# A change to a kernel

A Trainium2 kernel in Tile for eight cores. Each change is traced through the code before it is run; then its result is given, and at the end why.

## The inputs

From the reference program:

~~~python
D_MODEL = 1024
BATCH = 1
SEQ = 512
DEPTH = 1
CTX_LEN = 256
GRID_W = 64
NORM_EPS = 1e-6
A_GROUPS = 8
A_WIDTH = 1024
A_GW = A_WIDTH // A_GROUPS
A_CHUNK = 128
B_HEADS = 8
B_HEAD_DIM = 128
B_WIDTH = B_HEADS * B_HEAD_DIM
B_CHUNK = 64
SHORT_CONV = 3
D_FF = 2816
FFN_CONV = 3
OFF_K = 0
OFF_V = OFF_K + B_WIDTH
OFF_BA = OFF_V + B_WIDTH
OFF_Q = OFF_BA + 4 * B_HEADS
OFF_Z = OFF_Q + B_WIDTH
OFF_U = OFF_Z + B_WIDTH
OFF_AV = OFF_U + A_WIDTH
OFF_GA = OFF_AV + A_WIDTH
OFF_GB = OFF_GA + D_MODEL
IN_COLS = OFF_GB + D_MODEL
STATE_COLS = OFF_Q
kernel_name = 'hybrid_gmlp_gdn_dit_block'
_first_inputs = setup_float32
_narrow_inputs = setup_float32
~~~

The reference program's inputs, by name, type and shape, before any split over the cores:

~~~text
x: bfloat16 [1, 512, 1024]
c: bfloat16 [1, 1024]
ctx: bfloat16 [1, 256, 1024]
c_ctx: bfloat16 [1024]
w_mod: bfloat16 [1, 1024, 6144]
b_mod: bfloat16 [1, 6144]
norm1_g: bfloat16 [1, 1024]
w_in: bfloat16 [1, 1024, 8224]
conv_qkv: bfloat16 [1, 3, 3072]
a_log: bfloat16 [1, 2, 8]
dt_bias: bfloat16 [1, 2, 8]
onorm_g: bfloat16 [1, 128]
w_proj_b: bfloat16 [1, 1024, 1024]
a_ln_g: bfloat16 [1, 1024]
a_ln_b: bfloat16 [1, 1024]
a_ws: bfloat16 [1, 8, 128, 128]
a_bs: bfloat16 [1, 8, 128]
w_proj_a: bfloat16 [1, 1024, 1024]
w_out: bfloat16 [1, 1024, 1024]
norm2_g: bfloat16 [1, 1024]
w_up: bfloat16 [1, 1024, 5632]
ffn_conv_w: bfloat16 [1, 3, 2816]
ffn_conv_b: bfloat16 [1, 2816]
w_down: bfloat16 [1, 2816, 1024]
final_g: bfloat16 [1024]
~~~

## The kernel

This version passes the check below. Parts that the changes do not touch are left out, as marked.

~~~python
import numpy as np
import ml_dtypes
from concourse import mybir
import concourse.bass as bass
BF = mybir.dt.bfloat16
F32 = mybir.dt.float32
I32 = mybir.dt.int32
I16 = mybir.dt.int16
ALU = mybir.AluOpType
AF = mybir.ActivationFunctionType
G8 = [list(range(8))]
EPS = 1e-6
D = 1024
NB = 1056 + 1024
OFF_K, OFF_V, OFF_BA, OFF_Q = 0, 1024, 2048, 2080
OFF_Z, OFF_U, OFF_AV, OFF_GA = 3104, 4128, 5152, 6176
A8 = ("core_a", "core_b", "hbm")
LEVELS = [1, 2, 4, 8, 16, 32, 64]
def input_shard_spec():
    return {
        "x": (None, A8, None),
        "ctx": (None, A8, None),
# ... lines 23 to 32 left out
def _const_table():
# ... lines 34 to 38 left out
    def add(name, m):
        nonlocal pos
        cols[name] = (pos, pos + m.shape[1])
        pos += m.shape[1]
        mats.append(m.astype(np.float32))
    add("id", p == f)
    add("ones", np.ones((128, 128)))
    add("tf", p <= f)
    add("tb", p >= f)
# ... lines 48 to 51 left out
    for s in LEVELS:
        lo = np.array([b * 2 * s + t for b in range(64 // s) for t in range(s)])
        hi = lo + s
        i = np.arange(128)[:, None]
        add(f"mf{s}", np.where((i // (2 * s) == lo[None] // (2 * s)) & (i % (2 * s) >= s), 1.0, 0.0))
        add(f"mb{s}", np.where((i // (2 * s) == hi[None] // (2 * s)) & (i % (2 * s) < s), 1.0, 0.0))
    return np.concatenate(mats, 1).astype(ml_dtypes.bfloat16), cols
def kernel(tc, ins, outs):
    nc = tc.nc
    V, S, T, P = nc.vector, nc.scalar, nc.tensor, nc.gpsimd
# ... lines 62 to 69 left out
    def bank(name, shape, dt=F32, tag="b"):
        return ps.tile(shape, dt, name=name, tag=tag, bufs={"b": 5, "f": 2, "a": 1}[tag])
    cur = [eb]
    def tile(name, shape, dt=BF, pool=None, tag=None):
        return (pool or cur[0]).tile(shape, dt, name=name, **({"tag": tag, "bufs": 1} if tag else {}))
# ... lines 75 to 77 left out
    def C(name):
        a, b = ccol[name]
        return cst[:, a:b]
# ... lines 81 to 88 left out
    def rows(eng, t, r0, ap, n=128):
        k = ap.shape[-1] // n
        eng.dma_start(out=t[r0 : r0 + k, 0:n], in_=ap.rearrange("o (k p) -> (o k) p", p=n))
    xin = tile("xin", [96, D])
    wm1 = tile("wm1", [128, 8, 256], tag="wm1")
    nc.sync.dma_start(out=xin[0:64, :], in_=ins["x"][0])
    rows(nc.scalar, prm, 0, ins["c"])
    rows(nc.scalar, prm, 8, ins["c_ctx"].rearrange("(o d) -> o d", o=1))
    nc.scalar.dma_start(out=cst[:, 0:256], in_=ctab[:, 0:256])
    nc.sync.dma_start(out=xin[64:96, :], in_=ins["ctx"][0])
    nc.sync.dma_start(out=wm1[:], in_=w_mod[:, bass.ds(pid * 256, 256)].rearrange("(k p) f -> p k f", p=128))
    rows(nc.scalar, prn, 0, ins["norm1_g"])
    S.activation(one1[:], one1[:], AF.Tanh)
# ... lines 102 to 109 left out
    def wslice(name, off, n=128):
        t = tile(name, [128, 8, n], tag=name)
        d = nc.sync.dma_start(out=t[:], in_=w_in[:, bass.ds(pid * n + off, n)].rearrange("(k p) f -> p k f", p=128))
        return t, d
    wk, _ = wslice("wk", OFF_K)
    later = []
    wba = tile("wba", [128, 8, 32])
    later.append(nc.sync.dma_start(out=wba[:], in_=w_in[:, OFF_BA : OFF_BA + 32].rearrange("(k p) f -> p k f", p=128)))
    wq, d = wslice("wq", OFF_Q)
    later.append(d)
# ... lines 120 to 126 left out
    for j in range(2):
        later.append(nc.sync.dma_start(out=wg[:, :, 128 * j : 128 * j + 128], in_=w_in[:, bass.ds(pid * 128 + (OFF_GA + 1024 * j), 128)].rearrange("(k p) f -> p k f", p=128)))
    wz, d = wslice("wz", OFF_Z)
    later.append(d)
    def ld(eng, out_, in_):
        later.append(eng.dma_start(out=out_, in_=in_))
    aw = tile("aw", [128, 128])
    ld(nc.sync, aw[:], ins["a_ws"][0, 0])
    absr = tile("absr", [1, 128])
    ld(nc.sync, absr[:], ins["a_bs"][0])
    ld(nc.sync, prb[20:21, :], ins["a_ln_g"][:, :])
    lnb = tile("lnb", [128, 128])
    ld(nc.sync, lnb[:], ins["a_ln_b"].broadcast_to([128, 128]))
    ong = tile("ong", [128, 128])
    ld(nc.sync, ong[:], ins["onorm_g"].broadcast_to([128, 128]))
    wm2 = tile("wm2", [128, 8, 512])
    ld(nc.sync, wm2[:], w_mod[:, bass.ds(pid * 512 + 2048, 512)].rearrange("(k p) f -> p k f", p=128))
    ffp = tile("ffp", [4, 384])
    V.memset(ffp[:], 0.0)
    ld(nc.sync, ffp[0:3, 0:352], ins["ffn_conv_w"][0])
    ld(nc.sync, ffp[3:4, 0:352], ins["ffn_conv_b"][:, :])
    r8 = lambda ap: ap.rearrange("o (k p) -> (o k) p", p=128)
    ld(nc.sync, prb[0:8, :], r8(ins["norm2_g"]))
    ld(nc.sync, prb[8:16, :], r8(ins["final_g"].rearrange("(o d) -> o d", o=1)))
    ld(nc.sync, prb[16:20, :], r8(b_mod[:, bass.ds(pid * 512 + 2048, 512)]))
    def big(name, src, k, n, pool=None):
        t = tile(name, [128, k, n], pool=pool)
        for h in range(0, k, 2):
            later.append(nc.sync.dma_start(out=t[:, h : h + 2, :], in_=src[h * 128 : (h + 2) * 128, :].rearrange("(k p) f -> p k f", p=128)))
        return t
    wpa = big("wpa", ins["w_proj_a"][0], 8, 1024, sb)
# ... lines 158 to 163 left out
    lsg = tile("lsg", [128, 8, 8], F32, pool=sb)
    gag = [tile(f"gag{j}", [128, 8, 64], pool=sb) for j in range(2)]
    usg = tile("usg", [128, 8, 64], pool=sb)
    og = tile("og", [128, 8, 64], pool=sb)
    allout = [xg, cg, m1g, m2g, lsg, *gag, usg, og]
    ccx = [None, None]
    def open_cc(stack, tiles):
        ccx[0] = stack.enter_context(tc.collective(replica_groups=G8, shared_outs=[t[:] for t in tiles], sems=len(tiles)))
        ccx[1] = iter(ccx[0].sems)
    es2 = ExitStack()
    open_cc(es2, allout)
    def gather(dst, src, pat="R p f -> S p R f", rearr=False):
        cc = ccx[0]
        sem = next(ccx[1])
        inc = cc.remote_dma_broadcast_einops(dst, src, remote_sem=sem, **{"rearrange" if rearr else "repeat": pat})
        cc.wait_inc(sem, inc, acquire=[dst])
    def order(i_, j_, cls=mybir.DependencyClass.NoSync):
        tc.add_manual_dep(i_.ins, j_.ins.name, mybir.DependencyInfo(cls, mybir.DependencyReason.DATA), reason="order")
        return i_
    def nosync(i_, j_):
        return order(i_, j_)
    def sync(i_, j_):
        return order(i_, j_, mybir.DependencyClass.Sync)
    def warm(n, after):
        p = bank("warm", [128, 512], F32, "f")
        for _ in range(n):
            after = nosync(T.matmul(p[:], C("id"), cst[:, 0:512], start=True, stop=True), after)
        return after
    def rsqrt(x, shape, name):
        y = tile(name + "_y", shape, F32)
        t = tile(name + "_t", shape, F32)
        V.tensor_scalar(t[:].bitcast(I32), x.bitcast(I32), 1, None, ALU.logical_shift_right)
        V.tensor_scalar(y[:].bitcast(I32), t[:].bitcast(I32), -1, 0x5F3759DF, ALU.mult, ALU.add)
        for _ in range(2):
            V.scalar_tensor_tensor(t[:], x, -0.5, y[:], ALU.mult, ALU.mult)
            V.tensor_tensor(t[:], t[:], y[:], ALU.mult)
            V.scalar_tensor_tensor(y[:], t[:], 1.5, y[:], ALU.add, ALU.mult)
        return y
    pws = {}
    for nm_, e_ in (("m", -0.5), ("p", 0.5)):
        t_ = tile("pw" + nm_, [128, 1], F32, pool=sb)
        V.memset(t_[:], e_)
        pws[e_] = t_
    def power(x, shape, name, e, op0=None, s0=0.0):
        y = tile(name, shape, F32)
        if op0 is not None:
            P.tensor_scalar(y[:], x, s0, None, op0)
            x = y[:]
        return y, P.tensor_tensor(y[:], x, pws[e][0 : shape[0], 0:1].broadcast_to(shape), ALU.pow)
    sqj = tile("sqj", [96, D], tag="sqj")
    ssa = tile("ssa", [96, 2], F32)
    sq_i = S.activation(sqj[:, 0:512], xin[:, 0:512], AF.Square, accum_out=ssa[:, 0:1])
    V.tensor_tensor_reduce(sqj[:, 512:1024], xin[:, 512:1024], xin[:, 512:1024], 1.0, D * EPS, ALU.mult, ALU.add, ssa[:, 1:2])
    Yt = [[tile(f"Y{d}{l}", [128, 6, 128], pool=sb, tag=f"Y{d}{l}") for l in range(6)] for d in range(2)]
    yz = [(l, d) for l in range(6) for d in range(2)]
# ... lines 219 to 225 left out
    th = tile("cth", [128, 16], F32)
    nosync(S.activation(th[:], pT[:, 0:16], AF.Tanh, scale=0.5), sq_i)
    V.scalar_tensor_tensor(th[:], th[:], 1.0, pT[:, 0:16], ALU.add, ALU.mult)
    cT = tile("cT", [128, 8, 2], pool=sb)
    cT_i = V.tensor_scalar(cT[:].rearrange("p k v -> p v k"), th[:].rearrange("p (v k) -> p v k", v=2), 0.5, None, ALU.mult)
    ssx = tile("ssx", [96, 1], F32)
    ssx_i = nosync(V.tensor_scalar(ssx[:], ssa[:, 0:1], ssa[:, 1:2], 1.0 / D, ALU.add, ALU.mult), cT_i)
    rsx, rsx_i = power(ssx[:], [96, 1], "rsx", -0.5)
    nosync(rsx_i, zero_i)
    xn = tile("xn", [96, D], tag="xn")
    xn_i = V.tensor_scalar(xn[:, 0:512], xin[:, 0:512], rsx[:], None, ALU.mult)
    xn2_i = S.activation(xn[:, 512:1024], xin[:, 512:1024], AF.Copy, scale=rsx[:])
    m1p = bank("m1p", [128, 2, 2])
    for j in range(2):
        for k in range(8):
            m1_i = T.matmul(m1p[:, j, :], wm1[:, k, j * 128 : (j + 1) * 128], cT[:, k, :], start=k == 0, stop=k == 7)
    pnp = bank("pnp", [128, 10], BF)
    nosync(T.transpose(pnp[:], prn[:, :], cst[0:10, 0:10]), m1_i)
    pN = tile("pN", [128, 10], F32)
    nosync(V.tensor_copy(pN[:], pnp[:]), xn_i)
    n1T, b1T = pN[:, 0:8], pN[:, 8:10]
    m1s = tile("m1s", [128, 2, 2], F32)
    V.tensor_tensor(m1s[:], m1p[:], b1T.unsqueeze(2).broadcast_to([128, 2, 2]), ALU.add)
    fl = lambda t: t[:].rearrange("p a b -> p (a b)")
    fl3 = lambda t: t[:].rearrange("p r a b -> p r (a b)")
    gather(m1g[:], fl(m1s))
    cxp = bank("cxp", [128, 8, 32], BF)
    for k in range(8):
# ... lines 254 to 266 left out
    V.tensor_tensor(cts[:], ctf[:], bc(m1v[:, 0:8, 1:2], 32), ALU.add)
    gather(fl3(cg), fl(cts))
    gate = None
    for k in range(8):
        if k % 2:
            ins_ = V.tensor_scalar(xts[:, k, :], xtp[k % 2][:, k // 2, :], A1[:, k, 0:1], m1v[:, k, 0:1], ALU.mult, ALU.add)
        else:
            ins_ = S.activation(xts[:, k, :], xtp[k % 2][:, k // 2, :], AF.Identity, scale=A1[:, k, 0:1], bias=m1v[:, k, 0:1])
        pgate = ins_
    gather(fl3(xg), fl(xts))
    def pg(i_):
        tc.add_manual_dep(i_.ins, pgate.ins.name, mybir.DependencyInfo(mybir.DependencyClass.Sync, mybir.DependencyReason.DATA), reason="keep the queue free")
        return i_
    def tok_mm(outf, h, nt, w, after=None):
        for t in range(nt):
            for k in range(8):
                i_ = T.matmul(outf(t), h[:, k, 128 * t : 128 * t + 128], w[:, k, :], start=k == 0, stop=k == 7)
                if after is not None:
                    order(i_, after)
        return i_
    pe = [None]
    def pe_order(i_):
        if pe[0] is not None:
            order(i_, pe[0])
        pe[0] = i_
        return i_
    def mm(o, l, r, start, stop):
        return pe_order(T.matmul(o, l, r, start=start, stop=stop))
    def tr(o, i_):
        return pe_order(T.transpose(o, i_, C("id")))
    fills = []
    def fill(n):
        for _ in range(min(n, len(fills))):
            fills.pop(0)()
    hx = tile("hx", [128, 8, 512])
    hc = tile("hc", [128, 8, 256])
    for k in range(8):
        hc_i = P.tensor_copy(hc[:, k, :].rearrange("p (r f) -> p r f", r=8), cg[:, :, k, :])
        hg_i = hc_i if k == 0 else hg_i
    for d in later:
        sync(d, hg_i)
    wbs = tile("wbs", [128, 8, 4])
    wbs_i = pg(P.tensor_copy(wbs[:].unsqueeze(3), wba[:].rearrange("p k (c h) -> p k c h", h=8)[:, :, :, bass.ds(pid, 1)]))
    nosync(wbs_i, hc_i)
    for l, d in yz[4:]:
        nosync(zero(l, d), wbs_i)
    for k in range(8):
        hx_i = V.tensor_copy(hx[:, k, :].rearrange("p (r f) -> p r f", r=8), xg[:, :, k, :])
# ... lines 315 to 317 left out
    def proj_c(w, h, n, tag):
        st = {}
        def go(k):
            if k == 0:
                st["p"] = bank("pj", [128, n], F32, tag)
            mm(st["p"][:].rearrange("p (r f) -> p r f", r=8), w[:, k, :], h[:, :, k, :], k == 0, k == 7)
            if k == 7:
                st["r"] = eb.tile([128, n], BF, name="cvr", tag=f"cvr{n}", bufs=2)
                st["i"] = S.activation(st["r"][:], st["p"][:], AF.Copy)
        return st, [lambda k=k: go(k) for k in range(8)]
    def conv_c(st, wi, n, dst, tag, after=None):
        s2 = {}
        def go(k):
# ... lines 331 to 338 left out
            else:
                mm(y[:, 0 : n - 1], dg[:, 3 * wi + 2, :], r[:, 1:n], False, True)
                u = eb.tile([128, n], BF, name="cvu", tag=f"cvu{n}", bufs=2)
                t_ = s2["t"] = S.activation(u[:], y[:], AF.Tanh, scale=0.5)
                if after is not None:
                    nosync(t_, after[0])
                s2["v"] = V.scalar_tensor_tensor(dst, u[:], 1.0, y[:], ALU.add, ALU.mult)
        return s2, [lambda k=k: go(k) for k in range(3)]
    def run(ts):
        for t_ in ts:
            t_()
    def toks(src, n, nm, tag, evac):
        st = {}
        def go(t):
            if t == 0:
                st["tp"] = bank("tp" + nm, [128, n, 128], BF, tag)
            tr(st["tp"][:, t, :], src[:, t * 128 : (t + 1) * 128])
            if t == n - 1:
                evac(st["tp"])
        return [lambda t=t: go(t) for t in range(n)]
    def proj_tm(w, tag, st):
        def go(t, k):
            if t == 0 and k == 0:
                st["p"] = bank("pt", [128, 4, 128], F32, tag)
            st["i"] = mm(st["p"][:, t, :], hx[:, k, 128 * t : 128 * t + 128], w[:, k, :], k == 0, k == 7)
        return [lambda t=t, k=k: go(t, k) for t in range(4) for k in range(8)]
    def proj_cm(w, j0, tag, done):
        st = {}
        def go(b, k):
            if b == 0 and k == 0:
                st["p"] = bank("pu", [128, 512], F32, tag)
            mm(st["p"][:, 256 * b : 256 * b + 256].rearrange("p (r f) -> p r f", r=4), w[:, k, j0 : j0 + 128], xg[:, 4 * b : 4 * b + 4, k, :], k == 0, k == 7)
            if b == 1 and k == 7:
                done(st["p"])
        return [lambda b=b, k=k: go(b, k) for b in range(2) for k in range(8)]
# ... lines 374 to 383 left out
    for i in range(9):
        i_ = V.tensor_scalar(dg[:, i, :], C("id"), cvT[:, i // 3, i % 3 : i % 3 + 1], None, ALU.mult)
        if i > 2:
            order(i_, hx_i)
# ... lines 388 to 397 left out
    for t in range(6):
        for k in range(8):
            src = hc[:, k, 128 * t : 128 * t + 128] if t < 2 else hx[:, k, 128 * t - 256 : 128 * t - 128]
            mm(bap[:, t, :], src, wbs[:, k, :], k == 0, k == 7)
    za = tile("za", [128, 6, 2], F32)
# ... lines 403 to 405 left out
    tb = tile("tb", [128, 6, 2], F32)
    tb_i = S.activation(tb[:], bap[:, :, 0:2], AF.Tanh, scale=0.5)
    ze_i = S.activation(zab[:], zab[:], AF.Exp)
    kcv, t_ = conv_c(st_kx, 0, 512, kT[:, 256:768], "b")
    run(t_)
    nosync(kcv["t"], ze_i)
    order(kcv["v"], zab_i)
    eal = tile("eal", [128, 2], F32)
    nosync(S.activation(eal[:], alog[:], AF.Exp), pgate)
    zln = tile("zln", [128, 6, 2], F32)
    ln_i = nosync(S.activation(zln[:], zab[:], AF.Ln, bias=1.0), kcv["t"])
    nosync(ln_i, tb_i)
    lexp_i = nosync(S.activation(one1[:], one1[:], AF.Exp), ln_i)
    sq = tile("rksq", [128, 6, 128], tag="rksq")
    order(V.tensor_tensor(sq[:].rearrange("p t f -> p (t f)"), kT[:], kT[:], ALU.mult), zab_i)
# ... lines 421 to 426 left out
    for t in range(6):
        mm(ssp[:, t : t + 1], sq[:, t, :], C("ones")[:, 0:1], True, True)
    kss = tile("rkss", [128, 6], F32)
    V.tensor_scalar(kss[:], ssp[:], 4 * EPS, None, ALU.add)
    rk2 = tile("rk2", [128, 6], F32)
    V.reciprocal(rk2[:], kss[:])
# ... lines 433 to 435 left out
    for t0, n in ((0, 4), (4, 2)):
        b_ = bank("kk", [128, n, 128])
        for t in range(n):
            c = slice((t0 + t) * 128, (t0 + t + 1) * 128)
            mm(b_[:, t, :], kT[:, c], kT[:, c], True, True)
        kk.append(b_)
# ... lines 442 to 450 left out
    for i_ in (ka_i, kb_i):
        nosync(i_, g_i)
    st_vc, t_vc = proj_c(wv, cg, 256, "f")
    st_vx, t_vx = proj_c(wv, xg, 512, "f")
    run(t_vc)
    gt = tile("gt", [128, 2, 6, 128], tag="gt")
    E = tile("E", [128, 2, 6, 128])
    gf = g[:].rearrange("p d t -> p (d t)")
    for d in range(2):
        for t in range(6):
            i_ = (P if d == 1 and t > 2 else V).tensor_scalar(gt[:, d, t, :], C("tb" if d else "tf"), g[:, d, t : t + 1], None, ALU.mult)
            if d == 0:
                gtd_i = i_
            if not (d == 1 and t > 2):
                gtv_i = i_
            else:
                gtp_i = i_
    gh = tile("gh", [128, 12])
    gl = tile("gl", [128, 12])
    nosync(P.tensor_copy(gh[:], gf), gtp_i)
    gl_i = P.tensor_tensor(gl[:], gf, gh[:], ALU.subtract)
    qk4 = tile("qk4", [128, 6], F32)
    nosync(P.tensor_scalar(qk4[:], kss[:], 0.25, None, ALU.mult), gl_i)
    irk, _ = power(qk4[:], [128, 6], "irk", 0.5)
    for d in range(2):
        e0 = bank("e0", [128, 2, 128])
        st = C("sb" if d else "sf")
        mm(e0[:], st, gt[:, d, 0:2, :], True, True)
        S.activation(E[:, d, 0:2, :], e0[:], AF.Exp)
        e1 = bank("e1", [128, 4, 128])
        mm(e1[:], C("id"), C("nb" if d else "nf").unsqueeze(1).broadcast_to([128, 4, 128]), True, False)
        mm(e1[:], st, gt[:, d, 2:6, :], False, True)
        e_i = S.activation(E[:, d, 2:6, :], e1[:], AF.Exp)
        if d == 0:
            run(t_av[16:24])
    for t in (4, 5):
        nosync(S.activation(kkj[:, 1, t, :], kk[1][:, t - 4, :], AF.Copy, scale=njs[:, 1, t : t + 1]), e_i)
    for i_ in (ka_i, kb_i):
        nosync(i_, gtv_i)
    order(V.tensor_tensor(kkj[:, 1, 0:4, :], kk[0][:], kj(1, 0, 4), ALU.mult), gtv_i)
    cup = bank("cup", [128, 36])
    for o, m_, a, n in ((0, "tf", 0, 6), (6, "tb", 6, 6), (12, "sf", 0, 6), (18, "sb", 6, 6), (24, "ones", 0, 12)):
        mm(cup[:, o : o + n], C(m_), gh[:, a : a + n], True, False)
        mm(cup[:, o : o + n], C(m_), gl[:, a : a + n], False, True)
    ex = tile("ex", [128, 3, 2, 6], F32)
    ex_i = S.activation(ex[:].rearrange("p a d t -> p (a d t)"), cup[:], AF.Exp)
    nosync(ex_i, e_i)
    MT = tile("MT", [128, 2, 6, 128])
    for d in range(2):
# ... lines 500 to 509 left out
    for t in range(4):
        g_i = S.activation(va[:, t, :], av["p"][:, t, :], AF.Gelu_apprx_tanh, accum_out=lst[:, 0, t : t + 1])
        nosync(g_i, ex_i)
    gelu_i = [g_i]
    Ti = [tile(f"Ti{d}", [128, 6, 128]) for d in range(2)]
    Ri = [tile(f"Ri{d}", [128, 6, 128]) for d in range(2)]
    idb = C("id").unsqueeze(1).broadcast_to([128, 6, 128])
    for d in range(2):
        nosync(P.tensor_copy(Ti[d][:], idb), hc_i)
        nosync(P.tensor_copy(Ri[d][:], idb), hc_i)
    def half(ap, hi, s):
        v = ap.rearrange("p m (b h s) -> p m b h s", h=2, s=s)
        return v[:, :, :, 1 if hi else 0, :]
    def wide(ap, s):
        return ap.rearrange("p (b s) -> p b s", s=s).unsqueeze(1).broadcast_to([128, 6, 64 // s, s])
    chains = {}
    def chained(key, i_):
        if key in chains:
            order(i_, chains[key])
        chains[key] = i_
        return i_
    def first_level(d):
        tcol = half(Ti[d][:], d == 1, 1)
        yp = bank("yp", [128, 6, 64, 1])
        for m in range(6):
            mm(yp[:, m], MT[:, d, m, :], tcol[:, m], True, True)
        chained("v", V.copy_predicated(tcol, wide(C(f"{'mb' if d else 'mf'}1").bitcast(I16), 1), yp[:]))
    def first_r(d):
        rcol, msk = half(Ri[d][:], d == 0, 1), C(f"{'mf' if d else 'mb'}1")
        if d:
            return chained("v", V.copy_predicated(rcol, wide(msk.bitcast(I16), 1), half(MT[:, d], d == 0, 1)))
        r1 = tile(f"r1{d}", [128, 6, 64, 1])
        P.tensor_tensor(r1[:], half(MT[:, d], d == 0, 1), wide(msk, 1), ALU.mult)
        return P.tensor_tensor(rcol, rcol, r1[:], ALU.add)
    Ys = {}
    def step_y(d, s):
        Y = Yt[d][LEVELS.index(s) - 1]
        tcol = half(Ti[d][:], d == 1, s)
        yp = bank("yp", [128, 6, 64 // s, s])
        for m in range(6):
            mm(yp[:, m], MT[:, d, m, :], tcol[:, m], True, True)
        chained("v", V.tensor_tensor(half(Y[:], d == 1, s), yp[:], wide(C(f"{'mb' if d else 'mf'}{s}"), s), ALU.mult))
        Ys[d] = Y
    pend = {}
    def pre_z(d, s):
        if s < 64:
            tcol = half(Ti[d][:], d == 1, s)
            zp = pend["z", d] = bank("zp", [128, 6, 64 // s, s])
            if d:
                mm(zp[:], C("id"), tcol, True, False)
    def step_z(d, s):
        if s == 64:
            return
        tcol, yc = half(Ti[d][:], d == 1, s), half(Ys[d][:], d == 1, s)
        zp = pend["z", d]
        for m in range(6):
            mm(zp[:, m], Ri[d][:, m, :], yc[:, m], d == 0, d == 0 or m == 5)
        if d:
            chained("s", S.copy(tcol, zp[:]))
        else:
            chained("v", V.tensor_tensor(tcol, tcol, zp[:], ALU.add))
    def step_w(d, s):
        rcol = half(Ri[d][:], d == 0, s)
        wp = bank("wp", [128, 6, 64 // s, s])
        if d:
            mm(wp[:], C("id"), rcol, True, False)
        for m in range(6):
            mm(wp[:, m], Ys[d][:, m, :], rcol[:, m], d == 0, d == 0 or m == 5)
        if d:
            chained("s", S.copy(rcol, wp[:]))
        else:
            chained("v", V.tensor_tensor(rcol, rcol, wp[:], ALU.add))
    ktok = tile("ktok", [128, 6, 128])
# ... lines 583 to 587 left out
    QK = tile("QK", [128, 2, 4, 128], tag="xn")
# ... lines 589 to 592 left out
    def ev_k(tp):
        S.copy(ktok[:], tp[:])
        for d in range(2):
            nosync(P.tensor_tensor(nkg[:, d], ktok[:], col(nex[:, d], 6), ALU.mult), r0_i)
        for d in range(2):
            P.tensor_tensor(kd[:, d], ktok[:], col(jx[:, d], 6), ALU.mult)
    def ev_v(tp):
        for t in range(6):
            S.activation(vs[:, t, :], tp[:, t, :], AF.Copy, scale=irk[:, t : t + 1])
    def ev_q(tp):
        S.copy(qtok[:], tp[:])
        for d in range(2):
            P.tensor_tensor(qg[:, d], qtok[:], col(ex[:, 0, d, 2:6], 4), ALU.mult)
    qn = {}
    def q_norm(t):
        if t == 0:
            sq = tile("rqsq", [128, 4, 128])
            V.tensor_tensor(sq[:].rearrange("p t f -> p (t f)"), qT[:], qT[:], ALU.mult)
            qn["sq"], qn["p"] = sq, bank("rqssp", [128, 4], F32, "f")
        mm(qn["p"][:, t : t + 1], qn["sq"][:, t, :], C("ones")[:, 0:1], True, True)
        if t == 3:
            V.tensor_scalar(qss[:], qn["p"][:], 4 * EPS, None, ALU.add)
            V.tensor_scalar(rq2[:], qss[:], 16384.0 * EPS, None, ALU.mult)
    def qk_mm(t):
        if t == 0:
            qn["k"] = bank("qk", [128, 4, 128], F32, "f")
        mm(qn["k"][:, t, :], kT[:, (t + 2) * 128 : (t + 3) * 128], qT[:, t * 128 : (t + 1) * 128], True, True)
    def qk_done(d, h):
        for t in (2 * h, 2 * h + 1):
            S.activation(QKj[:, d, t, :], qn["k"][:, t, :], AF.Copy, scale=js[:, d, t + 2 : t + 3])
        if h:
            P.tensor_tensor(QK[:, d], QKj[:, d], E[:, d, 2:6, :], ALU.mult)
# ... lines 625 to 629 left out
    def mix_a():
        p = bank("awp", [128, 128], BF, "f")
        tr(p[:], aw[:])
        S.copy(awT[:], p[:])
    def mix_b():
        p = bank("scp", [128, 128], F32, "f")
        mm(p[:], lnb[:], awT[:], True, False)
        mm(p[:], C("ones")[0:1, :], absr[:], False, True)
        S.copy(sc[:], p[:])
    def late_a():
        p = bank("prbp", [128, 34], BF, "f")
        pe_order(T.transpose(p[:, 0:21], prb[:], cst[0:21, 0:21]))
        for j in range(3):
            pe_order(T.transpose(p[:, 22 + 4 * j : 26 + 4 * j], ffp[:, j * 128 : (j + 1) * 128], cst[0:4, 0:4]))
        S.copy(pB[:, 0:21], p[:, 0:21])
        S.copy(pB[:, 22:34], p[:, 22:34])
# ... lines 646 to 649 left out
    def z_done():
        p = zs_["p"]
        S.activation(zt[:], p[:], AF.Tanh, scale=0.5)
        V.scalar_tensor_tensor(zz[:].rearrange("p t f -> p (t f)"), zt[:].rearrange("p t f -> p (t f)"), 1.0, p[:].rearrange("p t f -> p (t f)"), ALU.add, ALU.mult)
        P.tensor_tensor(zz[:], zz[:], ong[:].unsqueeze(1).broadcast_to([128, 4, 128]), ALU.mult)
    def zf(n):
        return [t_z.pop(0) for _ in range(n)]
# ... lines 657 to 682 left out
    for n_, s in enumerate(LEVELS[1:]):
# ... lines 684 to 699 left out
        if n_ == 0:
            vsq = tile("vsq", [128, 128])
            for t in range(4):
                S.activation(vsq[:], va[:, t, :], AF.Square, accum_out=lst[:, 1, t : t + 1])
            gather(lsg[:], fl(lst))
    uT = tile("uT", [128, 512])
    gs = tile("gs", [128, 2, 512], tag="wk")
    t_u = proj_cm(wu, 0, "f", lambda p: S.activation(uT[:], p[:], AF.Gelu_apprx_tanh))
    def g_done(p, j):
        S.activation(gs[:, j, :], p[:], AF.Tanh, scale=0.5)
        gather(gag[j][:], gs[:, j, :], "R p (S f) -> S p R f", True)
    t_g = [t_ for j in range(2) for t_ in proj_cm(wg, j * 128, "f", lambda p, j=j: g_done(p, j))]
    A2 = tile("A2", [128, 8], F32, pool=sb)
# ... lines 713 to 715 left out
    def late_m(j):
        if j == 0:
            lt["m"] = bank("m2p", [128, 4], F32, "a")
        for k in range(8):
            mm(lt["m"][:, j : j + 1], wm2[:, k, j * 128 : (j + 1) * 128], cT[:, k, 0:1], k == 0, k == 7)
    def late_done():
        m2s = tile("m2s", [128, 4], F32)
        V.tensor_tensor(m2s[:], lt["m"][:], pB[:, 16:20], ALU.add)
        gather(m2g[:], m2s[:])
        V.scalar_tensor_tensor(A2[:], m2v[:, 16:24], 1.0, pB[:, 0:8], ALU.add, ALU.mult)
    def ln_stats():
        lsum = tile("lsum", [128, 8], F32)
        nosync(V.tensor_reduce(lsum[:], lsg[:].rearrange("p r f -> p f r"), axis=mybir.AxisListType.X, op=ALU.add), lt['sv'])
        V.tensor_scalar(lsum[:], lsum[:], 1.0 / D, None, ALU.mult)
        lvar = tile("lvar", [128, 4], F32)
        P.tensor_tensor(lvar[:], lsum[:, 0:4], lsum[:, 0:4], ALU.mult)
        P.tensor_tensor(lvar[:], lsum[:, 4:8], lvar[:], ALU.subtract)
        lrs, _ = power(lvar[:], [128, 4], "lrs", -0.5, ALU.add, EPS)
        lt['s'], lt['r'] = lsum, lrs
    def ln_apply():
        lsum, lrs = lt['s'], lt['r']
        for t in range(4):
            nosync(V.tensor_scalar(vln[:, t, :], va[:, t, :], lsum[:, t : t + 1], lrs[:, t : t + 1], ALU.subtract, ALU.mult), lt['on'])
    def mix_c():
        p = bank("smp", [128, 4, 128], F32, "f")
        for t in range(4):
            mm(p[:, t, :], vln[:, t, :], awT[:], True, True)
        V.scalar_tensor_tensor(us[:], p[:], pB[:, 20:21], sc[:].unsqueeze(1).broadcast_to([128, 4, 128]), ALU.mult, ALU.add)
        V.tensor_tensor(us[:].rearrange("p t f -> p (t f)"), us[:].rearrange("p t f -> p (t f)"), uT[:], ALU.mult)
        gather(usg[:], us[:].rearrange("p t f -> p (t f)"), "R p (S f) -> S p R f", True)
    WU = tile("WU", [128, 2, 6, 256])
    AT = tile("AT", [128, 2, 6, 128], tag="gt")
    GT = tile("GT", [128, 2, 4, 128], tag="sqj")
    St = tile("St", [128, 2, 6, 128], tag="kkj")
    orders = ([0, 1, 2, 3, 4, 5], [1, 0, 5, 4, 3, 2])
    def wu_part(i):
        for d in range(2):
            m0 = min(orders[d][i], orders[d][i + 1])
            wu_p = bank("wup", [128, 2, 256])
            for e in range(2):
                mm(wu_p[:, e, 0:128], Ri[d][:, m0 + e, :], nkg[:, d, m0 + e, :], True, True)
                mm(wu_p[:, e, 128:256], Ri[d][:, m0 + e, :], vs[:, m0 + e, :], True, True)
            (S.copy if d else V.tensor_copy)(WU[:, d, m0 : m0 + 2, :], wu_p[:])
    def at_part(i):
        if not 0 < i < 5:
            return
        for d in range(2):
            m = orders[d][i]
            ap_ = bank("atp", [128, 128])
            mm(ap_[:], WU[:, d, m, 0:128], kd[:, d, m, :], True, True)
            V.scalar_tensor_tensor(AT[:, d, m, :], C("id"), ex[:, 2, d, m : m + 1], ap_[:], ALU.mult, ALU.add)
    def st_part(i):
        for d in range(2):
            m = orders[d][i]
            sp = bank("sp", [128, 128])
            mm(sp[:], kd[:, d, m, :], WU[:, d, m, 128:256], True, i == 0)
            if i > 0:
                mm(sp[:], AT[:, d, m, :], St[:, d, m, :], False, True)
            nxt = orders[d][i + 1]
            if d:
                S.copy(St[:, d, nxt, :], sp[:])
            else:
                lt["sv"] = V.tensor_copy(St[:, d, nxt, :], sp[:])
    def gt_part(i):
        for d in range(2):
            m = orders[d][i]
            gp = bank("gtp", [128, 128])
            mm(gp[:], qg[:, d, m - 2, :], C("id"), True, False)
            mm(gp[:], WU[:, d, m, 0:128], QK[:, d, m - 2, :], False, True)
            S.copy(GT[:, d, m - 2, :], gp[:])
# ... lines 786 to 789 left out
    def out_part(t):
        op = ops[t] = bank("op", [128, 128])
        mm(op[:], QK[:, 0, t, :], WU[:, 0, t + 2, 128:256], True, False)
        mm(op[:], QK[:, 1, t, :], WU[:, 1, t + 2, 128:256], False, False)
        mm(op[:], GT[:, 0, t, :], St[:, 0, t + 2, :], False, False)
        mm(op[:], GT[:, 1, t, :], St[:, 1, t + 2, :], False, True)
        S.activation(osq[:, t % 2], op[:], AF.Square, accum_out=so[:, t : t + 1])
        lt['on'] = V.tensor_tensor(on[:, t, :], op[:], zz[:, t, :], ALU.mult)
# ... lines 798 to 841 left out
    for t in (1, 2, 0, 3):
        V.tensor_scalar(dgo[:, t, :], C("id"), ors[:, t : t + 1], 64.0 * 128.0**-0.5, ALU.mult, ALU.mult)
    fill(6)
    otp = bank("otp", [128, 512])
    for t in (1, 2, 0, 3):
        mm(otp[:, t * 128 : t * 128 + 128], on[:, t, :], dgo[:, t, :], True, True)
    oT = tile("oT", [128, 512])
    S.copy(oT[:, 0:256], otp[:, 0:256])
    S.copy(oT[:, 256:512], otp[:, 256:512])
    gather(og[:], oT[:], "R p (S f) -> S p R f", True)
    for j in range(4):
        late_m(j)
        fill(2)
    late_done()
    fill(len(fills))
    wu_src = ins["w_up"][0].rearrange("(k p) f -> p k f", p=128)
    yts = [(d, l) for l in range(6) for d in range(2)]
    def ytile(i_, name, shape):
        return tile(name, shape, pool=sb, tag="Y%d%d" % yts[i_])
    wup = [[], []]
    for e in range(2):
        for i in range(4):
            t_ = ytile(4 * e + i, f"wup{e}{i}", [128, 2, 352])
            nc.sync.dma_start(out=t_[:], in_=wu_src[:, 2 * i : 2 * i + 2, bass.ds(pid * 352 + 2816 * e, 352)])
            wup[e].append(t_)
    wdt = []
    for i in range(4):
        t_ = ytile(8 + i, f"wd{i}", [128, 3, 256])
        c = slice(256 * i, 256 * i + 256)
        nc.sync.dma_start(out=t_[:, 0:2, :], in_=ins["w_down"][0][0:256, c].rearrange("(k p) f -> p k f", p=128))
        nc.sync.dma_start(out=t_[0:96, 2, :], in_=ins["w_down"][0][256:352, c])
        wdt.append(t_)
    wupk = lambda e, k, a, n: wup[e][k // 2][:, k % 2, a : a + n]
    def proj64(w, src, tag):
        p = bank("p64", [128, 8, 64], F32, tag)
        for c in range(8):
            for k in range(8):
                mm(p[:, c, :], w[:, k, c * 128 : (c + 1) * 128], src[:, k, :], k == 0, k == 7)
        return p
    yap = proj64(wpa, usg, "f")
    mixa = tile("mixa", [128, 8, 64], pool=sb)
    mixa_i = V.scalar_tensor_tensor(mixa[:], gag[0][:], 1.0, yap[:], ALU.add, ALU.mult)
    es2.close()
    es1.close()
    lb = es.enter_context(tc.sbuf_pool(name="lb", bufs=1, reuse_waits="tile"))
    cur[0] = lb
    later.clear()
    mixb = tile("mixb", [128, 8, 64])
    x1 = tile("x1", [128, 8, 64], F32)
    xa = tile("xa", [128, 8, 64])
    q2 = tile("n2q", [128, 8, 64])
    act = [tile(f"act{h}", [128, 3, 256]) for h in range(2)]
    zpart = [tile("zpart0", [128, 8, 256])] + [tile(f"zpart1{i}", [128, 4, 256]) for i in range(2)]
    h2g = [tile(f"h2g{i}", [128, 8, 2, 64]) for i in range(4)]
    zg = [tile("zg0", [128, 8, 8, 32])] + [tile(f"zg1{i}", [128, 8, 4, 32]) for i in range(2)]
    fin = [tile(f"fin{h}", [32, 8, D]) for h in range(2)]
    r2g = tile("r2g", [128, 8, 64], F32)
    open_cc(es, h2g + [r2g] + zg + fin)
    hv = [slice(0, 4), slice(4, 8)]
    zero2 = tile("zero2", [128, 2, 64])
    V.memset(zero2[:], 0.0)
    sh2 = tile("sh2", [128, 8])
    V.tensor_copy(sh2[:], m2v[:, 8:16])
    gH = tile("gH", [128, 8], F32)
    V.tensor_scalar(gH[:], m2v[:, 0:8], 0.5, None, ALU.mult)
    gA = tile("gA", [128, 8], F32)
    V.tensor_tensor(gA[:], gH[:], A2[:], ALU.mult)
    xA = tile("xA", [128, 8, 64], F32)
    P.tensor_tensor(xA[:], xT[:], A2[:].unsqueeze(2).broadcast_to([128, 8, 64]), ALU.mult)
    def proj64h(w, src, h):
        p = bank("p64", [128, 4, 64])
        for c in range(4):
            for k in range(8):
                mm(p[:, c, :], w[:, k, (4 * h + c) * 128 : (4 * h + c + 1) * 128], src[:, k, :], k == 0, k == 7)
        return p
    for h in range(2):
        p = proj64h(wpb, og, h)
        V.scalar_tensor_tensor(mixb[:, hv[h]], gag[1][:, hv[h]], 1.0, p[:], ALU.add, ALU.mult)
        V.tensor_tensor(mixb[:, hv[h]], mixa[:, hv[h]], mixb[:, hv[h]], ALU.add)
    pq = [bank("p64q", [128, 2, 64]) for _ in range(4)]
    for h in range(4):
        mm(pq[h][:], C("id"), zero2[:], True, False)
    for kh in range(2):
        for h in range(4):
            p = pq[h]
            ks = (2 * h, 2 * h + 1)
            for k2 in ks:
                for k in range(4 * kh, 4 * kh + 4):
                    mm(p[:, k2 % 2, :], wo[:, k, k2 * 128 : (k2 + 1) * 128], mixb[:, k, :], False, k == 7 and k2 % 2 == 1)
            if kh == 0:
                continue
            for k2 in ks:
                V.scalar_tensor_tensor(xa[:, k2, :], p[:, k2 % 2, :], gA[:, k2 : k2 + 1], xA[:, k2, :], ALU.mult, ALU.add)
            gather(fl3(h2g[h]), xa[:, 2 * h : 2 * h + 2, :].rearrange("p a b -> p (a b)"))
            for k2 in ks:
                S.activation(x1[:, k2, :], p[:, k2 % 2, :], AF.Copy, scale=gH[:, k2 : k2 + 1])
    for h in range(2):
        V.tensor_tensor(x1[:, hv[h]], x1[:, hv[h]], xT[:, hv[h]], ALU.add)
        S.activation(q2[:, hv[h]], x1[:, hv[h]], AF.Square)
    cab = tile("cab", [128, 2, 3], F32)
    V.memset(cab[:], 0.0)
    cap = bank("cap", [128, 2, 3, 64], F32, "f")
    for e in range(2):
        for j in range(3):
            n = 128 if j < 2 else 96
            for k in range(8):
                mm(cap[0:n, e, j, :], wupk(e, k, j * 128, n), sh2[:, k : k + 1].broadcast_to([128, 64]), k == 0, k == 7)
    pp = bank("n2p", [128, 64])
    for k in range(8):
        n2_i = mm(pp[:], C("ones"), q2[:, k, :], k == 0, k == 7)
    n2m = tile("n2m", [128, 64], F32)
    n2m_i = V.tensor_scalar(n2m[:], pp[:], 1.0 / D, EPS, ALU.mult, ALU.add)
    r2 = rsqrt(n2m[:], [128, 64], "n2")
    gather(r2g[:], r2[:])
    V.tensor_copy(cab[:, :, 0:2], cap[:, :, 0:2, 0])
    V.tensor_copy(cab[0:96, :, 2:3], cap[0:96, :, 2:3, 0])
    pv = pB[:, 22:34].rearrange("p (j t) -> p j t", t=4)
    ca = cab[:, 0, :]
    aB = tile("aB", [128, 3], F32)
    V.tensor_tensor(aB[:], pv[:, :, 0], pv[:, :, 1], ALU.add)
    V.tensor_tensor(aB[:], aB[:], pv[:, :, 2], ALU.add)
    V.tensor_tensor(aB[:], aB[:], ca, ALU.mult)
    V.tensor_tensor(aB[:], aB[:], pv[:, :, 3], ALU.add)
    aE = tile("aE", [128, 2, 3], F32)
    for h in range(2):
        V.scalar_tensor_tensor(aE[:, h, :], pv[:, :, 2 * h], -1.0, ca, ALU.mult, ALU.mult)
        V.tensor_tensor(aE[:, h, :], aE[:, h, :], aB[:], ALU.add)
    HN = [128, 128, 96]
    def up_a(h, j):
        b0, n = 31 * h, HN[j]
        pa = bank("fa", [128, 8, 33])
        for k in range(8):
            mm(pa[0:n], wupk(0, k, j * 128, n), h2g[k // 2][:, :, k % 2, b0 : b0 + 33], k == 0, k == 7)
        u = lb.tile([128, 8, 33], F32, name="fa_u", tag="fa_u", bufs=2)
        V.tensor_tensor(u[0:n], pa[0:n], r2g[0:n, :, b0 : b0 + 33], ALU.mult)
        a = lb.tile([128, 8, 32], F32, name="fa_s", tag="fa_s", bufs=2)
        cw = [pv[0:n, j, t : t + 1] for t in range(4)]
        S.activation(a[0:n], u[0:n, :, h : h + 32], AF.Identity, scale=cw[1], bias=aB[0:n, j : j + 1])
        e0_ = 31 * h
        S.activation(a[0:n, :, e0_ : e0_ + 1], u[0:n, :, 32 * h : 32 * h + 1], AF.Identity, scale=cw[1], bias=aE[0:n, h, j : j + 1])
        if h == 0:
            V.scalar_tensor_tensor(a[0:n, :, 1:32], u[0:n, :, 0:31], cw[0], a[0:n, :, 1:32], ALU.mult, ALU.add)
            V.scalar_tensor_tensor(a[0:n], u[0:n, :, 1:33], cw[2], a[0:n], ALU.mult, ALU.add)
        else:
            V.scalar_tensor_tensor(a[0:n], u[0:n, :, 0:32], cw[0], a[0:n], ALU.mult, ALU.add)
            V.scalar_tensor_tensor(a[0:n, :, 0:31], u[0:n, :, 2:33], cw[2], a[0:n, :, 0:31], ALU.mult, ALU.add)
        ga = lb.tile([128, 256], BF, name="ga", tag="ga", bufs=2)
        S.activation(ga[0:n], a[0:n].rearrange("p r f -> p (r f)"), AF.Gelu_apprx_tanh)
        return ga
    def up_b(h, j, ga):
        n = HN[j]
        pb = bank("fb", [128, 8, 32])
        for k in range(8):
            mm(pb[0:n], wupk(1, k, j * 128, n), h2g[k // 2][:, :, k % 2, 32 * h : 32 * h + 32], k == 0, k == 7)
        bb = lb.tile([128, 8, 32], F32, name="fb_s", tag="fb_s", bufs=2)
        V.tensor_tensor(bb[0:n], pb[0:n], r2g[0:n, :, 32 * h : 32 * h + 32], ALU.mult)
        bf = bb[0:n].rearrange("p r f -> p (r f)")
        if h == 1 and j:
            V.scalar_tensor_tensor(act[h][0:n, j, :], bf, cab[0:n, 1, j : j + 1], ga[0:n], ALU.add, ALU.mult)
        else:
            P.tensor_scalar(bf, bf, cab[0:n, 1, j : j + 1], None, ALU.add)
            P.tensor_tensor(act[h][0:n, j, :], bf, ga[0:n], ALU.mult)
    def down(h, c, dp, js):
        for j in js:
            mm(dp[:], wdt[c // 2][0 : HN[j], j, c % 2 * 128 : c % 2 * 128 + 128], act[h][0 : HN[j], j, :], j == 0, j == 2)
        if 2 not in js:
            return
        z = zpart[1 + c // 4][:, c % 4, :] if h else zpart[0][:, c, :]
        if c % 2:
            S.activation(z, dp[:], AF.Copy, scale=m2v[:, 24 + c : 25 + c])
        else:
            V.tensor_scalar(z, dp[:], m2v[:, 24 + c : 25 + c], None, ALU.mult)
    x2, q3, xo, fo = [[tile(f"{nm}{h}", [128, 8, 32] if nm != "fo" else [32, 8, 128], F32 if nm == "x2" else BF) for h in range(2)] for nm in ("x2", "q3", "xo", "fo")]
    def zsum(h, z, c):
        n = c.stop - c.start
        zs = bank("zs", [128, n, 32], F32, "f")
        for r in range(8):
            mm(zs[:], C("id"), z[:, r], r == 0, r == 7)
        V.tensor_tensor(x2[h][:, c], zs[:], x1[:, c, 32 * h : 32 * h + 32], ALU.add)
        S.activation(q3[h][:, c], x2[h][:, c], AF.Square)
        V.tensor_tensor(xo[h][:, c], x2[h][:, c], pB[:, 8 + c.start : 8 + c.stop].unsqueeze(2).broadcast_to([128, n, 32]), ALU.mult)
    def final(h):
        s3 = bank("s3", [32, 1], F32, "f")
        for k in range(8):
            mm(s3[:], q3[h][:, k, :], C("ones")[:, 0:1], k == 0, k == 7)
        m3 = tile(f"m3{h}", [32, 1], F32)
        V.tensor_scalar(m3[:], s3[:], 1.0 / D, EPS, ALU.mult, ALU.add)
        r3, _ = power(m3[:], [32, 1], f"r3{h}", -0.5)
        fps = [bank(f"fp{i}", [32, 4, 128], BF, "af"[i]) for i in range(2)]
        for k in range(8):
            tr(fps[k // 4][:, k % 4, :], xo[h][:, k, :])
        V.tensor_scalar(fo[h][:, 0:4], fps[0][:], r3[:], None, ALU.mult)
        fo_i = S.activation(fo[h][:, 4:8], fps[1][:], AF.Copy, scale=r3[:])
        gather(fin[h][:], fo[h][:].rearrange("p a b -> p (a b)"))
        return fo_i
    for j in range(3):
        up_b(0, j, up_a(0, j))
    up_b(1, 0, up_a(1, 0))
    for c in range(8):
        down(0, c, bank("dp", [128, 256]), (0, 1, 2))
    gather(zg[0][:], zpart[0][:], "R p c (S f) -> S p R c f", True)
    g1, g2 = up_a(1, 1), up_a(1, 2)
    up_b(1, 1, g1)
    zsum(0, zg[0], slice(0, 8))
    up_b(1, 2, g2)
    dps = [bank("dp", [128, 256]) for _ in range(5)]
    for c in range(5):
        down(1, c, dps[c], (0, 1))
    final(0)
    for c in range(8):
        if c < 5:
            down(1, c, dps[c], (2,))
        else:
            down(1, c, bank("dp", [128, 256]), (0, 1, 2))
        if c % 4 == 3:
            z = 1 + c // 4
            gather(zg[z][:], zpart[z][:], "R p c (S f) -> S p R c f", True)
    o = out[0].rearrange("(r h p) d -> h p r d", h=2, p=32)
    nc.sync.dma_start(out=o[0], in_=fin[0][:])
    for i in range(2):
        zsum(1, zg[1 + i], slice(4 * i, 4 * i + 4))
    final(1)
    nc.sync.dma_start(out=o[1], in_=fin[1][:])
    es.close()
~~~

## The check

Each version is built for the chip and then run in the instruction-level simulator with its race detector on. The run must end, and the outputs must be finite and agree with the reference within bounds. A version can fail by a data race, a semaphore race, a deadlock, NaN or inf, wrong values, a read of memory that it has not written, or a refusal by the build. The simulator fills memory that was never written with NaN and refuses most reads of bytes that still belong to an earlier tile. Tile gives a tile its slot at its first write; tiles of one tag take their slots in the order in which the code first writes them, while other ready work may be reordered; a deadlock over slots is found when the kernel is built.

## Change 1, to the kernel above

~~~diff
--- before.py
+++ after.py
@@ -894,12 +894,16 @@
     zpart = [tile("zpart0", [128, 8, 256])] + [tile(f"zpart1{i}", [128, 4, 256]) for i in range(2)]
     h2g = [tile(f"h2g{i}", [128, 8, 2, 64]) for i in range(4)]
     zg = [tile("zg0", [128, 8, 8, 32])] + [tile(f"zg1{i}", [128, 8, 4, 32]) for i in range(2)]
-    fin = [tile(f"fin{h}", [32, 8, D]) for h in range(2)]
+    fin = [tile("fin0", [32, 8, D])] + [tile(f"fin1{h}", [32, 8, D // 2]) for h in range(2)]
     r2g = tile("r2g", [128, 8, 64], F32)
     open_cc(es, h2g + [r2g] + zg + fin)
     hv = [slice(0, 4), slice(4, 8)]
     zero2 = tile("zero2", [128, 2, 64])
     V.memset(zero2[:], 0.0)
+    onesf = tile("onesf", [64, 128], F32)
+    V.memset(onesf[:], 1.0)
+    idf = tile("idf", [64, 64], F32)
+    V.tensor_copy(idf[:], C("id")[0:64, 0:64])
     sh2 = tile("sh2", [128, 8])
     V.tensor_copy(sh2[:], m2v[:, 8:16])
     gH = tile("gH", [128, 8], F32)
@@ -916,8 +920,10 @@
         return p
     for h in range(2):
         p = proj64h(wpb, og, h)
-        V.scalar_tensor_tensor(mixb[:, hv[h]], gag[1][:, hv[h]], 1.0, p[:], ALU.add, ALU.mult)
-        V.tensor_tensor(mixb[:, hv[h]], mixa[:, hv[h]], mixb[:, hv[h]], ALU.add)
+        mb_i = V.scalar_tensor_tensor(mixb[:, hv[h]], gag[1][:, hv[h]], 1.0, p[:], ALU.add, ALU.mult)
+        if h:
+            nosync(mb_i, mx_i)
+        mx_i = V.tensor_tensor(mixb[:, hv[h]], mixa[:, hv[h]], mixb[:, hv[h]], ALU.add)
     pq = [bank("p64q", [128, 2, 64]) for _ in range(4)]
     for h in range(4):
         mm(pq[h][:], C("id"), zero2[:], True, False)
@@ -946,13 +952,6 @@
             n = 128 if j < 2 else 96
             for k in range(8):
                 mm(cap[0:n, e, j, :], wupk(e, k, j * 128, n), sh2[:, k : k + 1].broadcast_to([128, 64]), k == 0, k == 7)
-    pp = bank("n2p", [128, 64])
-    for k in range(8):
-        n2_i = mm(pp[:], C("ones"), q2[:, k, :], k == 0, k == 7)
-    n2m = tile("n2m", [128, 64], F32)
-    n2m_i = V.tensor_scalar(n2m[:], pp[:], 1.0 / D, EPS, ALU.mult, ALU.add)
-    r2 = rsqrt(n2m[:], [128, 64], "n2")
-    gather(r2g[:], r2[:])
     V.tensor_copy(cab[:, :, 0:2], cap[:, :, 0:2, 0])
     V.tensor_copy(cab[0:96, :, 2:3], cap[0:96, :, 2:3, 0])
     pv = pB[:, 22:34].rearrange("p (j t) -> p j t", t=4)
@@ -967,13 +966,27 @@
         V.scalar_tensor_tensor(aE[:, h, :], pv[:, :, 2 * h], -1.0, ca, ALU.mult, ALU.mult)
         V.tensor_tensor(aE[:, h, :], aE[:, h, :], aB[:], ALU.add)
     HN = [128, 128, 96]
-    def up_a(h, j):
+    def mean_rms(q, n, name):
+        p = bank(name + "p", [n, 1], F32, "f")
+        for k in range(8):
+            mm(p[:], q[:, k, :], C("ones")[:, 0:1], k == 0, k == 7)
+        m = tile(name + "m", [n, 1], F32)
+        V.tensor_scalar(m[:], p[:], 1.0 / D, EPS, ALU.mult, ALU.add)
+        return power(m[:], [n, 1], name, -0.5)[0]
+    ups = {}
+    def up_mm(e, h, j, ks):
+        n, b0, w = HN[j], 31 * h if e == 0 else 32 * h, 33 - e
+        if 0 in ks:
+            ups[e, h, j] = bank("fa" if e == 0 else "fb", [128, 8, w])
+        p = ups[e, h, j]
+        for k in ks:
+            mm(p[0:n], wupk(e, k, j * 128, n), h2g[k // 2][:, :, k % 2, b0 : b0 + w], k == 0, k == 7)
+    K8 = tuple(range(8))
+    def up_a(h, j, ks=K8):
+        up_mm(0, h, j, ks)
         b0, n = 31 * h, HN[j]
-        pa = bank("fa", [128, 8, 33])
-        for k in range(8):
-            mm(pa[0:n], wupk(0, k, j * 128, n), h2g[k // 2][:, :, k % 2, b0 : b0 + 33], k == 0, k == 7)
         u = lb.tile([128, 8, 33], F32, name="fa_u", tag="fa_u", bufs=2)
-        V.tensor_tensor(u[0:n], pa[0:n], r2g[0:n, :, b0 : b0 + 33], ALU.mult)
+        V.tensor_tensor(u[0:n], ups[0, h, j][0:n], r2g[0:n, :, b0 : b0 + 33], ALU.mult)
         a = lb.tile([128, 8, 32], F32, name="fa_s", tag="fa_s", bufs=2)
         cw = [pv[0:n, j, t : t + 1] for t in range(4)]
         S.activation(a[0:n], u[0:n, :, h : h + 32], AF.Identity, scale=cw[1], bias=aB[0:n, j : j + 1])
@@ -988,15 +1001,13 @@
         ga = lb.tile([128, 256], BF, name="ga", tag="ga", bufs=2)
         S.activation(ga[0:n], a[0:n].rearrange("p r f -> p (r f)"), AF.Gelu_apprx_tanh)
         return ga
-    def up_b(h, j, ga):
+    def up_b(h, j, ga, ks=K8):
+        up_mm(1, h, j, ks)
         n = HN[j]
-        pb = bank("fb", [128, 8, 32])
-        for k in range(8):
-            mm(pb[0:n], wupk(1, k, j * 128, n), h2g[k // 2][:, :, k % 2, 32 * h : 32 * h + 32], k == 0, k == 7)
         bb = lb.tile([128, 8, 32], F32, name="fb_s", tag="fb_s", bufs=2)
-        V.tensor_tensor(bb[0:n], pb[0:n], r2g[0:n, :, 32 * h : 32 * h + 32], ALU.mult)
+        V.tensor_tensor(bb[0:n], ups[1, h, j][0:n], r2g[0:n, :, 32 * h : 32 * h + 32], ALU.mult)
         bf = bb[0:n].rearrange("p r f -> p (r f)")
-        if h == 1 and j:
+        if h == 1 and j == 2:
             V.scalar_tensor_tensor(act[h][0:n, j, :], bf, cab[0:n, 1, j : j + 1], ga[0:n], ALU.add, ALU.mult)
         else:
             P.tensor_scalar(bf, bf, cab[0:n, 1, j : j + 1], None, ALU.add)
@@ -1021,45 +1032,59 @@
         S.activation(q3[h][:, c], x2[h][:, c], AF.Square)
         V.tensor_tensor(xo[h][:, c], x2[h][:, c], pB[:, 8 + c.start : 8 + c.stop].unsqueeze(2).broadcast_to([128, n, 32]), ALU.mult)
     def final(h):
-        s3 = bank("s3", [32, 1], F32, "f")
-        for k in range(8):
-            mm(s3[:], q3[h][:, k, :], C("ones")[:, 0:1], k == 0, k == 7)
-        m3 = tile(f"m3{h}", [32, 1], F32)
-        V.tensor_scalar(m3[:], s3[:], 1.0 / D, EPS, ALU.mult, ALU.add)
-        r3, _ = power(m3[:], [32, 1], f"r3{h}", -0.5)
+        r3 = mean_rms(q3[h], 32, f"r3{h}")
         fps = [bank(f"fp{i}", [32, 4, 128], BF, "af"[i]) for i in range(2)]
         for k in range(8):
             tr(fps[k // 4][:, k % 4, :], xo[h][:, k, :])
         V.tensor_scalar(fo[h][:, 0:4], fps[0][:], r3[:], None, ALU.mult)
-        fo_i = S.activation(fo[h][:, 4:8], fps[1][:], AF.Copy, scale=r3[:])
-        gather(fin[h][:], fo[h][:].rearrange("p a b -> p (a b)"))
-        return fo_i
-    for j in range(3):
-        up_b(0, j, up_a(0, j))
+        S.activation(fo[h][:, 4:8], fps[1][:], AF.Copy, scale=r3[:])
+        if h == 0:
+            gather(fin[0][:], fo[0][:].rearrange("p a b -> p (a b)"))
+        else:
+            for i in range(2):
+                gather(fin[1 + i][:], fo[1][:, 4 * i : 4 * i + 4].rearrange("p a b -> p (a b)"))
+    lo, hi = (0, 1, 2, 3), (4, 5, 6, 7)
+    up_mm(0, 0, 0, lo)
+    up_mm(1, 0, 0, lo)
+    r2c = mean_rms(q2, 64, "r2c")
+    up_mm(0, 0, 1, lo)
+    ga = up_a(0, 0, hi)
+    up_b(0, 0, ga, hi)
+    r2d = tile("r2d", [64, 64], F32)
+    V.tensor_scalar(r2d[:], idf[:], r2c[:], None, ALU.mult)
+    r2p = bank("r2p", [128, 64], F32, "f")
+    mm(r2p[:], onesf[:], r2d[:], True, True)
+    r2 = tile("r2", [128, 64], F32)
+    V.tensor_copy(r2[:], r2p[:])
+    gather(r2g[:], r2[:])
+    up_b(0, 1, up_a(0, 1, hi))
+    up_b(0, 2, up_a(0, 2))
     up_b(1, 0, up_a(1, 0))
+    up_b(1, 1, up_a(1, 1))
+    ga = up_a(1, 2)
     for c in range(8):
         down(0, c, bank("dp", [128, 256]), (0, 1, 2))
     gather(zg[0][:], zpart[0][:], "R p c (S f) -> S p R c f", True)
-    g1, g2 = up_a(1, 1), up_a(1, 2)
-    up_b(1, 1, g1)
-    zsum(0, zg[0], slice(0, 8))
-    up_b(1, 2, g2)
+    up_b(1, 2, ga)
     dps = [bank("dp", [128, 256]) for _ in range(5)]
     for c in range(5):
         down(1, c, dps[c], (0, 1))
-    final(0)
     for c in range(8):
         if c < 5:
             down(1, c, dps[c], (2,))
         else:
             down(1, c, bank("dp", [128, 256]), (0, 1, 2))
+        if c == 3:
+            zsum(0, zg[0], slice(0, 8))
         if c % 4 == 3:
             z = 1 + c // 4
             gather(zg[z][:], zpart[z][:], "R p c (S f) -> S p R c f", True)
+    final(0)
     o = out[0].rearrange("(r h p) d -> h p r d", h=2, p=32)
     nc.sync.dma_start(out=o[0], in_=fin[0][:])
     for i in range(2):
         zsum(1, zg[1 + i], slice(4 * i, 4 * i + 4))
     final(1)
-    nc.sync.dma_start(out=o[1], in_=fin[1][:])
+    for i in range(2):
+        nc.sync.dma_start(out=o[1][:, :, 512 * i : 512 * i + 512], in_=fin[1 + i][:])
     es.close()
~~~

### Trace

1. Hunks in order.
 - `fin` becomes `fin0` [32,8,1024] plus two `fin1{h}` [32,8,512] tiles. `open_cc` takes `sems=len(tiles)`.
 - New F32 tiles `onesf` [64,128] and `idf` [64,64].
 - A scheduling edge goes between the `mixb` halves on the Vector engine.
 - The `n2p` bank, `n2m`, `rsqrt` and `gather(r2g[:], r2[:])` leave their place after `cap`.
 - `mean_rms`, `ups` and `up_mm` are added. `up_a` and `up_b` take `ks`.
 - `up_b` moves h=1, j=1 to GpSimd.
 - `final` uses `mean_rms` and splits the second gather.
 - The tail is reordered, and `gather(r2g[:], r2[:])` reappears in it. `zsum(0)` and `final(0)` move, and the last store is split.

2. Semaphore count against gathers. The tiles are 4 `h2g` + 1 `r2g` + 3 `zg` + 3 `fin` = 11. The gathers are 4 in the `pq` loop, 1 for `r2g`, 1 for `zg[0]`, 2 for `zg[1]` and `zg[2]`, 1 for `fin[0]`, and 2 for `fin[1]` and `fin[2]`, giving 11. `next(ccx[1])` never runs out, and each gather has its own semaphore.

3. Shapes of the split `fin`. For i=0 the source `fo[1][:, 0:4]` flattens to [32,512], and for i=1 `fo[1][:, 4:8]` does the same. With `"R p f -> S p R f"` and R=8 the destination is [32,8,512], which matches. The stores write `o[1][:, :, 0:512]` and `o[1][:, :, 512:1024]`, so all 1024 columns are covered. The `fin` bytes are unchanged: 16384 before, 8192+8192 now. The new small tiles add a few hundred bytes per partition and several are removed, so no total is needed.

4. Are the `mixb` edges circular? For h=0, `mx_i` is assigned from the `tensor_tensor`. For h=1, `nosync(mb_i, mx_i)` names that earlier instruction on the same engine. `mb_i` for h=1 does not feed `mx_i` of h=0. No cycle arises.

5. Is the new rms arithmetic legal and right? `mean_rms(q2, 64, "r2c")` uses `q2[:, k, :]` [128,64] as stationary and a [128,1] ones column as moving, so the output is [64,1] in an "f" bank. The sum over 8 k is scaled by 1/D with EPS added, into SBUF tile `r2cm`. `power` then runs on GpSimd with SBUF operands only, which suits the PSUM rule for that engine. `r2d = idf * r2c` is a [64,64] diagonal. `mm(r2p[:], onesf[:], r2d[:], True, True)` sums over 64 partitions and gives `r2[f]` on all 128 rows. `idf` and `onesf` are written before use. The values are those wanted.

6. Do the split accumulation groups hold? `up_mm(0,0,0,lo)` allocates `ups[0,0,0]` with k=0 as start. `up_a(0,0,hi)` continues at k=4..7 without `0 in ks`, so the same bank is used, and k=7 stops it. `up_mm(1,0,0,lo)` and `up_mm(0,0,1,lo)` hold two other banks. The Trainium skill's PSUM page says a `first_mm` clears only its own bank. Three banks of tag "b" are open out of 5, each its own tile, so the clears do not meet. `[128,8,33]` F32 is 1056 B, inside 2 KiB.

7. Who writes `r2g`, and when, against its first read? The lines in trace order are:
 - `up_mm(0, 0, 0, lo)`, `up_mm(1, 0, 0, lo)`
 - `r2c = mean_rms(q2, 64, "r2c")`
 - `up_mm(0, 0, 1, lo)`
 - `ga = up_a(0, 0, hi)`
 - `up_b(0, 0, ga, hi)`
 - `r2d`, `r2p`, `r2`, then `gather(r2g[:], r2[:])`.

 Inside `up_a(0, 0, hi)` b0=0 and n=128. After the k=4..7 matmuls comes `V.tensor_tensor(u[0:n], ups[0, h, j][0:n], r2g[0:n, :, b0 : b0 + 33], ALU.mult)`. That reads `r2g[0:128, :, 0:33]`. `up_b(0, 0, ga, hi)` then reads `r2g[0:128, :, 0:32]`.

8. Does anything earlier write `r2g`? It is created by `r2g = tile("r2g", [128, 8, 64], F32)` and handed to `open_cc`, which registers it as a shared output and puts no data in it. The old `gather(r2g[:], r2[:])`, which stood before every `up_a`, is deleted. No `memset` touches it. The only writer left is the gather, traced after the two reads.

9. Could dependency tracking put the read behind the gather anyway? `gather` ends in `cc.wait_inc(sem, inc, acquire=[dst])`, and that acquisition of `dst` is made only when the call is traced. Dependencies come from the access history, so a read traced first cannot depend on a later write. It can only make the later acquisition follow it. No `nosync`, `sync` or `order` in the hunk names the gather as predecessor of `u`.

10. Could the read hang instead? Its inputs are `ups[0,0,0]`, finished by k=7, and `r2g`, which has no traced producer. Its matmuls need `h2g`, whose gathers are traced earlier. Nothing makes it wait for `r2`. Through `pe_order` the later `mm(r2p...)` follows the matmuls of `up_b(0,0)`, and those need no `r2g`. No cycle shows, provided `open_cc` has given the shared tile its place; that builder detail is not printed, but an unwritten tile is being read in either case.

11. What does the read find? `lb` opens after `es1.close()`, so its space is fresh or holds bytes of earlier tiles. Fresh bytes are NaN, and bytes of an earlier tile are refused. A peer's broadcast has also not been waited for, so the read and the remote write are unordered on this core. That race is a second effect of the same line, while the unwritten read is met as soon as `u` executes. Each core's own broadcast source `r2` also hangs on `r2p`, whose matmul sits behind `up_b(0,0)` on TensorE, so data arriving by luck before the read is unlikely.

12. Later trips. `up_b(0, 1, up_a(0, 1, hi))` stands after the gather and is covered by it. `ups[0,0,1]` was begun with `lo`, and `ups[1,0,1]` is begun whole with K8. Only j=0 of h=0 is exposed.

13. Tail. `ga` of `up_a(1,2)` is kept over the `down(0, ...)` loop and consumed by `up_b(1, 2, ga)`, with no further `ga` allocation between. `down(0, c)` follows all three `act[0]` writes. Five `dps` hold all "b" banks, and c=0..4 close and evacuate them in order before c=5 asks for one. `zsum(0)` at c=3 uses tag "f" and follows the gather of `zg[0]`. `final(0)` follows `zsum(0)` and precedes the store of `fin[0]`. These close.

14. The GpSimd path for h=1, j=1 takes `bb`, `cab` and `ga`, all in SBUF, and writes `act[1]`. That is legal.

15. Weighing. The single certain fault is the read of `r2g` in `up_a(0, 0, hi)` and `up_b(0, 0, ga, hi)` ahead of its only writer. An unordered remote write is the possible companion. The forecast is a read of memory not yet written or still holding another tile's bytes.

Verdict before the run: it reads memory that it has not written, or goes out of bounds (chance of passing: 3 in 100).

### Result

The version read memory that it had not written, or went out of bounds.

~~~text
concourse.bass_interp.WorkerFailure: Worker process crashed during simulation: 1 (exit code 1), 2 (exit code 1), 3 (exit code 1), 4 (exit code 1), 5 (exit code 1), 6 (exit code 1), 7 (exit code 1), 8 (exit code 1)
Worker 1 raised RuntimeError: Attempt to read data for sbuf tensor r2g_1515 (id: 188) accessed memory that's potentially conflicting with
- kkj_505 (line 74, id: 93)
- St_1054 (line 74, id: 144)
~~~

## Trying a fix

Steps 7 to 9 found it, and step 11 the refusal: the message's `r2g_1515` still holds bytes of `kkj_505` and `St_1054`, line 74 being the `tile` helper. A repair must trace both evacuations after `gather(r2g[:], r2[:])`; only they move, so the early matmuls stay.

~~~diff
--- before.py
+++ after.py
@@ -1049,6 +1049,6 @@
     r2c = mean_rms(q2, 64, "r2c")
     up_mm(0, 0, 1, lo)
-    ga = up_a(0, 0, hi)
-    up_b(0, 0, ga, hi)
+    up_mm(0, 0, 0, hi)
+    up_mm(1, 0, 0, hi)
     r2d = tile("r2d", [64, 64], F32)
     V.tensor_scalar(r2d[:], idf[:], r2c[:], None, ALU.mult)
@@ -1058,4 +1058,5 @@
     V.tensor_copy(r2[:], r2p[:])
     gather(r2g[:], r2[:])
+    up_b(0, 0, up_a(0, 0, ()), ())
     up_b(0, 1, up_a(0, 1, hi))
     up_b(0, 2, up_a(0, 2))
~~~

Every `r2g` read now follows the acquisition in `gather`, and `r2` needs none of those reads. With empty `ks`, `up_mm` allocates and multiplies nothing. Three "b" banks stay open across the gather and the fourth and fifth remain for later tiles, so no slot cycle shows. Sizes and semaphore counts are unchanged. The remaining risk is a fault in the fp32 broadcast or the reordered tail that the first one hid; it looks small. Chance of passing: 87 in 100.

The patched version passed the check.

The run confirms that moving the two evacuations behind the gather removes the refused read; the patched version was not run on a chip. The patch cures the fault and keeps the early matmuls, giving up only elementwise work placed before `gather(r2g[:], r2[:])`. The block from `r2d` to that gather could instead have gone above `up_a(0, 0, hi)`, which would put fewer matmuls ahead of `r2p`; that version was not run.

## Why change 1 failed

The deciding rule is settled from the tools' source: by default `cc.wait_inc` executes nothing, and its `acquire=[dst]` binds only this core's later accesses. Before the change, the gather preceded every `up_a`, and that order protected the reads.

A chip would be harmed by the code as written: the matmul sums in `ups` would be multiplied by leftover bytes, or by a broadcast only partly landed (not run).

The trace in hindsight. The forecast was right. Steps 7 to 9 decided it.

Step 3 is loose: "The new small tiles add a few hundred bytes". `onesf` 512, `idf` 256, `r2d` 256 and `r2` 256 make 1280 bytes; `n2m`, `n2_y` and `n2_t` give back 768, so about 512 net, apart from the 4-byte `r2cm` and `r2c` and any padding.

Step 11 left fresh bytes or earlier tiles' bytes open; the message settles it as earlier tiles' bytes. Its remark that early arrival is "unlikely" is a guess. The companion race it named was not reported; the patched version lacks it, since its reads follow the gather. Step 10's doubt about a hang is closed, because simulation reached the read and the patched version ran to the end.

To carry over. When a gather is moved down past helper calls, list every operand those helpers read, not just their matmul inputs. Check that each read that needs the gathered data stands after the `wait_inc` that acquires the buffer.
